# Transformer block: dilated and gated sparse attention, then a SiLU feed-forward

A Trainium2 kernel in Tile, and a series of changes to it. Each change is traced through the code, then its result is given.

The kernel projects the input, runs dilated heads and heads with compressed, selected and windowed branches, and then a gated feed-forward whose matrix products are formed from seven block products, `P1` to `P7`. Each fp32 operand of the projections and the feed-forward products is split into a high part, written by ScalarE, and a low part, written by VectorE, and three matmuls accumulate into PSUM. `tick` advances by one half unit: it runs the weight splits booked in `turns`, issues loads, and then runs the deferred steps in `lag` that are due. Weights arrive in `raw` and `rawx` tiles counted by `free`; hidden terms are stored to `scr` and fetched back into `term` one chunk at a time. The order of the code on each engine, the tile dependencies and the slots of each tag order the work.

## The inputs

The reference program's inputs, by name, type and shape:

~~~text
x: float32 [1, 512, 2048]
norm1_g: float32 [1, 2048]
w_in: float32 [1, 2048, 5656]
cmp_pe_k: float32 [1, 32, 128]
cmp_w1_k: float32 [1, 4096, 256]
cmp_w2_k: float32 [1, 256, 128]
cmp_pe_v: float32 [1, 32, 128]
cmp_w1_v: float32 [1, 4096, 256]
cmp_w2_v: float32 [1, 256, 128]
grp_norm_a: float32 [1, 1024]
grp_norm_b: float32 [1, 1024]
w_out: float32 [1, 2048, 2048]
norm2_g: float32 [1, 2048]
w_gate: float32 [1, 2048, 5632]
w_up: float32 [1, 2048, 5632]
w_down: float32 [1, 5632, 2048]
final_g: float32 [2048]
~~~

## The kernel

This version passes the check below. Parts that the changes do not touch are left out, as marked.

~~~python
import math
from collections import deque
from contextlib import ExitStack
import numpy as np
import concourse.bass as bass
import concourse.tile as tile
from concourse import mybir
from concourse._compat import with_exitstack
F32 = mybir.dt.float32
F32R = mybir.dt.float32r
AF = mybir.ActivationFunctionType
OP = mybir.AluOpType
S = 512
D = 2048
KB = D // 128
HD = 128
NH = 8
FF = 5632
FB = FF // 128
PH = 4
PAIRS = 20
NCH = PAIRS // PH
FC = 2 * PAIRS
PASS2 = tuple(8 * b + a for a in range(8) for b in range(2))
EPS = 1e-6
BIG = 1e30
TWO = 2
AHEAD = (1, 2)
CLOSE = (1, 2, 3, 4)
OFF_QA, OFF_KA, OFF_VA, OFF_QB = 0, 1024, 2048, 3072
OFF_KC, OFF_VC, OFF_KS, OFF_VS, OFF_KW, OFF_VW, OFF_G = 4096, 4352, 4608, 4864, 5120, 5376, 5632
SM_G1, SM_G2, SM_GF, SM_GA, SM_GB, SM_PK, SM_PV = 0, 16, 32, 48, 56, 64, 96
NSM = 128
NCMP = 31
MH, ML, WH, WL = 32, 32, 16, 16
W1_AFTER = {"ks": (0, 0), "kw": (0, 3), "vs": (4, 3), "vw": (3, 3)}
def plan():
    p = [("c", u) for u in range(8)]
    n = 0
    for name in ("ks", "kw", "vs", "vw"):
        for half in range(2):
            p.append(("in", name, 0, half))
            for _ in range(W1_AFTER[name][half]):
                p.append(("w1", n))
                n += 1
    for j in range(NH):
        if j == 4:
            for name in ("ks", "kw", "vs", "vw"):
                for half in range(2):
                    p.append(("in", name, 1, half))
        for name in ("qb", "qa", "ka", "va"):
            for half in range(2):
                p.append(("in", name, j, half))
    for half in (1, 0):
        p += [("out", nb, half) for nb in (range(KB) if half else PASS2)]
    p += [("quad", f, q) for f in range(FB) for q in range(4)]
    p += [("dq", c, m, q) for c in range(NCH) for m in range(4) for q in range(4)]
    return p
IN_OFF = {"ks": OFF_KS, "kw": OFF_KW, "vs": OFF_VS, "vw": OFF_VW, "qb": OFF_QB, "qa": OFF_QA,
          "ka": OFF_KA, "va": OFF_VA}
@with_exitstack
def block_kernel(ctx: ExitStack, tc: tile.TileContext, xt, wst, wdn, smalls, wg, w2c, bias, ident_in, out):
    nc = tc.nc
    ctx.enter_context(tc.manual_schedule())
    units = plan()
    pe, act, dve, pool_e, sp = nc.tensor, nc.scalar, nc.vector, nc.gpsimd, nc.sync
    base = ctx.enter_context(tc.tile_pool(name="base", bufs=1))
    wp = ctx.enter_context(tc.tile_pool(name="wp", bufs=1))
    ps = ctx.enter_context(tc.tile_pool(name="ps", bufs=1, space=bass.MemoryType.PSUM))
    scp = ctx.enter_context(tc.tile_pool(name="scp", bufs=1, space=bass.MemoryType.DRAM))
    def placed(pool, n, at, **kw):
        return pool.tile([128, n + 64], F32R, **kw)[:, at:at + n]
    sm = base.tile([128, NSM], F32, name="sm")
    ident = base.tile([128, 128], F32, name="ident")
    ones = base.tile([128, 128], F32, name="ones")
    slot = {x: base.tile([128, KB * S + 64], F32R, name="a" + x) for x in "hl"}
# ... lines 77 to 80 left out
    warm = ps.tile([128, 512], F32, tag="misc", name="warm")
    for _ in range(12):
        pe.matmul(warm[:, :128], ones, ones, start=True, stop=True)
    raws = {}
    state = {"load": 0, "split": 0}
    LA = 4
    free = {"raw": LA, "rawx": 0}
    tag_of = {}
    n_units = next(u for u, d in enumerate(units) if d[0] == "quad")
    loads = [(u, wst[u], None) for u in range(n_units)]
    for u in range(n_units, len(units), 4):
        a11, a21, a22, a12 = (wst[u + q] for q in range(4))
        loads += [((u, "A11"), a11, None), ((u, "Y"), a21, a22), ((u, "A12"), a12, None), ((u, "X"), a21, a11),
                  ((u, "A22"), a22, None)]
    loads += [(("fin", k), wdn[2 * k:2 * k + 2].rearrange("n p c -> p n c"), None) for k in range(KB // 2)]
    pools = {"raw": wp}
    def load_to(n):
        while state["load"] < min(n, len(loads)):
            tag = max(free, key=lambda t: (free[t], t))
            if not free[tag]:
                return
            free[tag] -= 1
            key, src, more = loads[state["load"]]
            t = pools[tag].tile([128, 1024], F32, tag=tag, name="raw", bufs=LA if tag == "raw" else 2)
            if key in (0, 1):
                for k in range(2):
                    c = slice(512 * k, 512 * k + 512)
                    sp.dma_start(t[:, c], src[:, c])
            elif len(src.shape) == 3:
                sp.dma_start(t.rearrange("p (n c) -> p n c", n=2), src)
            else:
                sp.dma_start(t, src)
            if more is not None:
                pool_e.dma_start(t, more, accum_op=OP.add)
            raws[key] = t
            tag_of[key] = tag
            state["load"] += 1
    def release(key):
        del raws[key]
        free[tag_of[key]] += 1
    late = {}
    lag = deque()
    ring = {}
    def wsplit(n, even):
        if n not in ring:
            ring.pop(n - 3, None)
            ring[n] = wp.tile([128, 2048 + 64], F32R, tag="w", name="w", bufs=3)
        at = MH if even else WH
        return ring[n][:, at:at + 1024], ring[n][:, at + 1024:at + 2048]
    class Job:
        def __init__(self, src, n=None, part=None, prep=None, load=None, dst=None, even=False, done=(), width=1024):
            self.src, self.n, self.part, self.prep, self.load, self.dst = src, n, part, prep, load, dst
            self.even, self.done, self.width = even, done, width
        def first(self):
            if self.load:
                self.load()
            if self.dst:
                self.h, self.l = self.dst()
            else:
                self.h, self.l = wsplit(self.n, self.even)
                if self.part is not None:
                    c = slice(512 * self.part, 512 * self.part + 512)
                    self.h, self.l = self.h[:, c], self.l[:, c]
            act.activation(self.h, self.src(), AF.Copy)
        def second(self):
            dve.tensor_tensor(self.l, self.src(), self.h.bitcast(F32), op=OP.subtract)
            for key in self.done:
                release(key)
    def half_of(u, k):
        return lambda: raws[u][:, 512 * k:512 * k + 512]
    jobs = []
    for u, d in enumerate(units[:n_units]):
        for k in range(2):
            jobs.append(Job(half_of(u, k), load=lambda u=u: load_to(u + 1), even=True, done=(u,) if k else ()))
    n_plain = len(jobs)
    k = 2 * units.index(("out", 0, 1))
# ... lines 157 to 159 left out
    def split_to(n):
        while state["split"] < min(n + 1, n_plain + 1):
            i = state["split"]
            if i < n_plain:
                jobs[i].first()
            if i:
                jobs[i - 1].second()
            state["split"] += 1
    wide = {}
    turns = {}
    def mm3(o, wh, wl, mh, ml, start, stop):
        pe.matmul(o, wh, mh, start=start, stop=False)
        pe.matmul(o, wh, ml, start=False, stop=False)
        pe.matmul(o, wl, mh, start=False, stop=stop)
    pos = {"half": 0}
    side_hook = [lambda: None]
    def tick():
        i = pos["half"]
        pos["half"] += 1
        if i < n_plain:
            split_to(i + (AHEAD[i] if i < len(AHEAD) else 3))
        for f in turns.pop(i, ()):
            f()
        load_to(i // 2 + LA + (2 if i // 2 + LA + 2 > n_units else 0) if i < n_plain else len(loads))
        while lag and lag[0][0] <= i:
            lag.popleft()[1]()
        return i
    def next_half():
        i = tick()
        j = jobs[i] if i < n_plain else wide[i]
        return j.h, j.l
    def later(n, f):
        i = len(lag)
        while i and lag[i - 1][0] > pos["half"] + n:
            i -= 1
        lag.insert(i, (pos["half"] + n, f))
    def flush():
        while lag:
            lag.popleft()[1]()
    def run_unit(subs):
        for k in range(0, len(subs), 4):
            h, l = next_half()
            for s in range(4):
                o, mh, ml, st, sp_ = subs[k + s]
                mm3(o, h[:, 128 * s:128 * s + 128], l[:, 128 * s:128 * s + 128], mh, ml, st, sp_)
                if s % 2:
                    side_hook[0]()
    class Rsqrt:
        def __init__(self, cols, width, eps=None):
            nt = len(cols)
            p = ps.tile([128, 512], F32, tag="misc", name="prs")
# ... lines 211 to 213 left out
            rs = base.tile([128, 8, 8], F32, tag="rs", name="rs", bufs=2)
            self.rs = rs
            self.v, self.y, self.z = v, y, z = rs[:, 0, :nt], rs[:, 1, :nt], rs[:, 2, :nt]
            if eps is None:
                dve.tensor_scalar(v, p[:, :32 * nt:32], 1.0 / width, EPS, op0=OP.mult, op1=OP.add)
            else:
                dve.scalar_tensor_tensor(v, p[:, :32 * nt:32], 1.0 / width, eps, op0=OP.mult, op1=OP.add)
            act.activation(y, v, AF.Sqrt)
            dve.reciprocal(y, y)
            dve.scalar_tensor_tensor(z, y, -0.5, v, op0=OP.mult, op1=OP.mult)
            dve.tensor_tensor(z, z, y, op=OP.mult)
            dve.scalar_tensor_tensor(y, z, 1.5, y, op0=OP.add, op1=OP.mult)
        def invert(self):
            dve.tensor_tensor(self.z, self.v, self.y, op=OP.mult)
            dve.tensor_scalar(self.v, self.v, EPS, None, op0=OP.mult)
    class Spread:
        def __init__(self, col, on_act=False):
            self.n = col.shape[-1]
            self.r = base.tile([128, 512], F32, tag="r", name="r", bufs=2)
            for t in range(self.n):
                r = self.r[:, 128 * t:128 * t + 128]
                if on_act:
                    act.activation(r, ident, AF.Copy, scale=col[:, t:t + 1])
                else:
                    dve.tensor_scalar(r, ident, col[:, t:t + 1], None, op0=OP.mult)
        def __call__(self, copy=True, tag="misc", bufs=1):
            pb = ps.tile([128, 512], F32, tag=tag, name="prb", bufs=bufs)
            for t in range(self.n):
                c = slice(128 * t, 128 * t + 128)
                pe.matmul(pb[:, c], ones, self.r[:, c], start=True, stop=True)
            if not copy:
                return pb
            act.activation(self.r[:, :128 * self.n], pb[:, :128 * self.n], AF.Copy)
            return self.r
    def tokens(*accs):
        return [[a[:, 128 * t:128 * t + 128] for a in accs] for t in range(accs[0].shape[-1] // 128)]
    def split_act(i, src, gain):
        act.activation(ah[:, i, :], src, AF.Copy, scale=gain)
        dve.scalar_tensor_tensor(al[:, i, :], src, gain, ah[:, i, :].bitcast(F32), op0=OP.mult,
                                 op1=OP.subtract)
    attn = ExitStack()
    ap_ = attn.enter_context(tc.tile_pool(name="attn", bufs=1))
    osb = ap_.tile([128, KB, S], F32, name="osb")
    gates = ap_.tile([128, 4, 32], F32, name="gates")[:, :, :24]
    kc = ap_.tile([128, 64], F32, name="kc")
    acc = ap_.tile([128, 2, S], F32, name="acc")
    cmp_ = ExitStack()
    cp = cmp_.enter_context(tc.tile_pool(name="cmp", bufs=1))
    kvs = cp.tile([128, 2, 2, 16, 2, 2, 32], F32R, name="kvs")
    wgt = cp.tile([128, KB, 24], F32, name="wgt")
    wgs = cp.tile([128, KB, 2, 24], F32R, name="wgs")
# ... lines 265 to 268 left out
    def tmp(name="tmp"):
        return ap_.tile([128, S], F32, tag="tmp", name=name, bufs=3)
    act.dma_start(sm, smalls)
    xc = {}
    def load_x(k):
        t = tmp("xc")
        sp.dma_start(t, xt[k])
        xc[k] = t
# ... lines 277 to 279 left out
    pc = [ps.tile([128, 512], F32, tag=t, name="pc", bufs=2) for t in ("proj", "proj", "sc", "sc")]
    def square(k, x):
        t = acc[:, 0, :] if k == 0 else cp.tile([128, S], F32, tag="ku", name="xsq", bufs=2)
        act.activation(t, x, AF.Square)
        if k:
            dve.tensor_tensor(acc[:, 0, :], acc[:, 0, :], t, op=OP.add)
# ... lines 286 to 301 left out
    pg = ps.tile([128, 512], F32, tag="o", name="pg")
# ... lines 303 to 309 left out
    def kv_low():
        if pend:
            l, u, h = pend.pop()
            dve.tensor_tensor(l, u, h.bitcast(F32), op=OP.subtract)
    def kv_part(s, g, v):
# ... lines 315 to 321 left out
        u = cp.tile([128, S], F32, tag="ku", name="ku", bufs=2)
# ... lines 323 to 336 left out
    def task():
        (tasks.popleft() if tasks else kv_low)()
    side_hook[0] = task
    gated = []
    def gates_in():
        gated.append(tmp())
        dve.tensor_tensor(gated[0][:48, :], pg[:48, :], r1[:48, :], op=OP.mult)
    tasks.insert(2, gates_in)
    def gates_out():
        t = gated[0]
        p = ps.tile([128, 4, 128], F32, tag="misc", name="pgt")
        for b in range(4):
            pe.transpose(p[:, b, :48], t[:48, 128 * b:128 * b + 128], ident[:48, :48])
        act.activation(gates, p[:, :, :24], AF.Copy)
        dve.tensor_tensor(gates, gates, p[:, :, 24:48], op=OP.add)
        act.activation(gates, gates, AF.Sigmoid)
    hid = {}
    def w1_unit(n):
        s, i = divmod(n, 8)
        if n == 0:
            hid[0] = ps.tile([128, 512], F32, tag="t", name="phid", bufs=2)
            hid[1] = ps.tile([128, 512], F32, tag="t", name="phid", bufs=2)
# ... lines 359 to 370 left out
    def compressed(s):
        pt = ps.tile([128, 512], F32, tag="misc", name="phidt")
# ... lines 373 to 386 left out
        p2 = ps.tile([128, 512], F32, tag="misc", name="pcmp")
# ... lines 388 to 400 left out
    def in_unit(p, half):
        run_unit([(p, ah[:, 8 * half + k, :], al[:, 8 * half + k, :], half == 0 and k == 0,
                   half == 1 and k == 7) for k in range(8)])
    def kvq(tag):
        return ap_ if tag[1] in "sw" else late["pool"]
    def evac(p, tag, scale=None, keep=False):
        t = tmp()
        if scale is None:
            dve.tensor_tensor(t, p, r1, op=OP.mult)
        else:
            dve.scalar_tensor_tensor(t, p, scale, r1, op0=OP.mult, op1=OP.mult)
        ph, pl = (MH, ML) if tag[0] == "k" else (WH, WL)
        h = placed(kvq(tag), S, ph, tag=tag + "h", name=tag + "h")
        l = placed(kvq(tag), S, pl, tag=tag + "l", name=tag + "l")
        act.activation(h, t, AF.Copy)
        dve.tensor_tensor(l, t, h.bitcast(F32), op=OP.subtract)
        return (h, l, t) if keep else (h, l)
    def evac_v(p):
        t = tmp()
        dve.tensor_tensor(t, p, r1, op=OP.mult)
        return t
    def v_turn(t, tag):
        p = ps.tile([128, 512], F32, tag="misc", name="pv")
        for b in range(4):
            pe.transpose(p[:, 128 * b:128 * b + 128], t[:, 128 * b:128 * b + 128], ident)
        h = placed(kvq(tag), S, WH, tag=tag + "h", name=tag + "h")
        l = placed(kvq(tag), S, WL, tag=tag + "l", name=tag + "l")
        act.activation(h, p, AF.Copy)
        dve.tensor_tensor(l, p, h.bitcast(F32), op=OP.subtract)
        return (h, l)
    SCALE = -1.0 / math.sqrt(HD)
    def load_bias(i):
        b = late["pool"].tile([128, 640], F32, tag="bias", name="bias", bufs=2)
        sp.dma_start(b, bias[i])
        return b
    class Att:
        def __init__(self, kind, q, k, v, bias_t, gate, o, first, last, done=None):
            self.kind, self.q, self.k, self.v, self.bias = kind, q, k, v, bias_t
            self.gate, self.o, self.first, self.last, self.done = gate, o, first, last, done
            self.e = {}
            self.s_steps = [self.cmp_s] if kind == "cmp" else [lambda: self.s([3]), lambda: self.s([2]),
                                                               lambda: self.s([1, 0])]
            self.t_steps = [self.cmp_t, self.cmp_pv] if kind == "cmp" else [
                lambda: self.t([3]), lambda: self.t([2]), lambda: self.t([1, 0]), self.pv]
        def scale_rows(self, e, den, t, guard):
            if guard:
                dve.tensor_scalar(den, den, 1e-30, None, op0=OP.max)
            dve.reciprocal(den, den)
            if self.gate is None:
                dve.tensor_scalar(e, e, den, None, op0=OP.mult)
            else:
                dve.tensor_scalar(e, e, den, gates[:, t, self.gate:self.gate + 1], op0=OP.mult, op1=OP.mult)
        def s(self, tiles):
            p = ps.tile([128, 512], F32, tag="sc", name="psc", bufs=2)
            e = late["pool"].tile([128, 128 * sum(t + 1 for t in tiles)], F32, tag=f"e{tiles[0]}", name="e")
            st = late["pool"].tile([128, 4], F32, tag="st", name="st", bufs=4)
# ... lines 457 to 477 left out
        def t(self, tiles):
            p = ps.tile([128, 512], F32, tag="t", name="pt", bufs=2)
# ... lines 480 to 493 left out
        def pv(self):
            vh, vl = self.v()
            if self.first:
                self.o["p"] = ps.tile([128, 512], F32, tag="o", name="po")
# ... lines 498 to 507 left out
        def cmp_s(self):
            p = ps.tile([128, 512], F32, tag="sc", name="psc", bufs=2)
            e = late["pool"].tile([128, 4, 32], F32, tag="ec", name="ec")
            e3 = late["e3"]
            st = late["pool"].tile([128, 16], F32, tag="stc", name="stc", bufs=2)
# ... lines 513 to 527 left out
        def cmp_t(self):
            p = ps.tile([128, 512], F32, tag="t", name="pt", bufs=2)
            for t in range(4):
                pe.transpose(p[:96, 128 * t:128 * t + 128], late["e3"][:, t, :, :], ident)
            src = p.rearrange("p (b q) -> p b q", q=128)
            act.activation(et_h[:96, 0:4, :], src[:96], AF.Copy)
            dve.tensor_tensor(et_h[64:96, 0:4, :], src[64:96], et_h[64:96, 0:4, :].bitcast(F32), op=OP.subtract)
        def cmp_pv(self):
            self.o["p"] = ps.tile([128, 512], F32, tag="o", name="po")
            pe.matmul(self.o["p"], self.v(), et_h[:96, 0:4, :], start=True, stop=False)
# ... lines 538 to 540 left out
    SLACK = 2
# ... lines 542 to 582 left out
    def idle():
        return not queue and cur["s"] is None and cur["t"] is None and not cur["ready"]
    class V:
        def __init__(self, x=None):
            self.x = x
        def ready(self):
            return self.x is not None
        def __call__(self):
            return self.x
    first_acc = {0: True, 1: True}
    def head_done(i, grp):
        def f(p):
            act.activation(osb[:, i, :], p, AF.Copy)
            a = acc[:, grp, :]
            if first_acc[grp]:
                act.activation(a, p, AF.Square)
                first_acc[grp] = False
            else:
                t = tmp("osq")
                act.activation(t, p, AF.Square)
                pool_e.tensor_tensor(a, a, t, op=OP.add)
        return f
    def proj_block(upto=None):
        return ps.tile([128, 512], F32, tag="proj", name="pp", bufs=2)
    kv = {}
    n1 = 0
    def kv_group(g, w1):
        nonlocal n1
        for name in ("ks", "kw", "vs", "vw"):
# ... lines 612 to 627 left out
            else:
                kv[name] = V()
                t = evac_v(p)
                queue.append(lambda t=t, name=name, v=kv[name]: setattr(v, "x", v_turn(t, name)))
    kv_group(0, True)
    cmp_.close()
    late["pool"] = attn.enter_context(tc.tile_pool(name="attn2", bufs=1))
    et_h = placed(late["pool"], 13 * 128, MH, name="et_h").rearrange("p (a b) -> p a b", b=128)
    et_l = placed(late["pool"], 13 * 128, ML, name="et_l").rearrange("p (a b) -> p a b", b=128)
    late["e3"] = late["pool"].tile([128, 4, 3, 32], F32, name="ecs")
# ... lines 638 to 640 left out
    for _ in range(2):
        queue.appendleft(lambda: next(comp[1], None))
    side_hook[0] = step
    for j in range(NH):
# ... lines 645 to 650 left out
        for half in range(2):
            in_unit(p, half)
        q = evac(p, "qb", SCALE, True)
        o = {}
        queue.append(Att("cmp", q, kc[:, 32 * g:32 * g + 32],
                         V(et_h[:96, 7 + 3 * g, :]), bb, 3 * j, o, True, False))
        queue.append(Att("sel", q, kv["ks"], kv["vs"], bb, 3 * j + 1, o, False, False))
        queue.append(Att("win", q, kv["kw"], kv["vw"], bb, 3 * j + 2, o, False, True, head_done(8 + j, 1)))
        p = proj_block()
        for half in range(2):
# ... lines 661 to 666 left out
        v = V()
        queue.append(Att("dil", q, k, v, ba, None, {}, True, True, head_done(j, 0)))
        p = proj_block()
        for half in range(2):
            in_unit(p, half)
            if j == NH - 1 and half == 0:
                cur["late"] = 1
                for i in range(8):
                    later(i // 2, lambda i=i: split_act(i, osb[:, 8 + i, :], sm[:, SM_GB + i:SM_GB + i + 1]))
        t = evac_v(p)
        queue.append(lambda t=t, v=v: setattr(v, "x", v_turn(t, "va")))
    ORDER0 = ("P1", "P5", "P2", "P7", "P4", "P6", "P3")
    ORDER = ("P1", "P5", "P6", "P2", "P7", "P3", "P4")
    def at(i, f):
        turns.setdefault(i, []).append(f)
    def quad_jobs(u, order, even):
        def raw(k):
            return lambda: raws[u, k]
        def comb(k):
            def f():
                dve.tensor_tensor(raws[u, "Y"], raws[u, "Y"], raws[u, k], op=OP.add)
                release((u, k))
            return f
        r = {"P1": Job(raw("A11"), even=even), "P5": Job(raw("Y")), "P6": Job(raw("Y"), prep=comb("A11")),
             "P2": Job(raw("A12")), "P7": Job(raw("X"), done=((u, "X"),)),
             "P3": Job(raw("Y"), prep=comb("A12"), done=((u, "Y"),)), "P4": Job(raw("A22"), done=((u, "A22"),))}
        return [r[p] for p in order]
    def kept(nb):
        def f():
            t, n = ("B11", "T1", "B21", "T4", "")[nb // 2 % 5], nb % 2 + (2 if nb > 9 else 0)
            return tuple(slot[t + x][:, WH + 512 * n:WH + 512 * n + 512] for x in "hl")
        return f
    sched = [("g", f, 0) for f in range(FB)] + [("d", c, m) for c in range(NCH) for m in range(4)]
    now_at = n_plain
    for i, (kind, f, m) in enumerate(sched):
        for job in quad_jobs(n_units + 4 * i, ORDER if i else ORDER0, i in (1, 2) or i % 8 == 5):
            job.n = now_at // 2
            wide[now_at] = job
            at(now_at - 4, job.first)
            at(now_at - 3, job.second)
            if job.prep:
                at(now_at - 5, job.prep)
            now_at += 2
    for i in turns:
        if i % 2:
            turns[i].sort(key=lambda f: f.__name__ != "second")
    for nb in range(KB):
        job = wide[now_at] = Job(lambda nb=nb: raws["fin", nb // 2][:, 512 * (nb % 2):512 * (nb % 2) + 512],
                                 dst=kept(nb), done=(("fin", nb // 2),) if nb % 2 else ())
        at(now_at - 4, job.first)
        at(now_at - 3, job.second)
        now_at += 1
    def out_unit(half, tag="proj"):
        p = ps.tile([128, 512], F32, tag=tag, name="pab", bufs=2)
        c = 8 - 8 * half
        run_unit([(p, ah[:, c + k, :], al[:, c + k, :], k == 0, k == 7) for k in range(8)])
        return p
    rest = {}
    def close_attention():
        side_hook[0] = lambda: None
        def norms():
            r = rest["r"] = Rsqrt(tokens(acc[:, 0, :]) + tokens(acc[:, 1, :]), NH * HD)
            r.invert()
        def turn_a():
            rest["a"] = Spread(rest["r"].z[:, :4])
        def turn_q():
            r = rest["r"]
            rest["a"] = rest["a"](False, "o")
            dve.tensor_tensor(r.z[:, 4:], r.y[:, 4:], r.z[:, :4], op=OP.mult)
            rest["q"] = Spread(r.z[:, 4:])
        def close():
            rest["q"] = rest["q"]()
            attn.close()
            ffn = rest["ffn"] = ctx.enter_context(tc.tile_pool(name="ffn", bufs=1))
            for name in ("B11", "T1", "B21", "T4"):
                for x in "hl":
                    slot[name + x] = ffn.tile([128, 2048 + 64], F32R, name=name + x)
                term[name] = tuple(slot[name + x][:, at:at + 2048].rearrange("p (a b) -> p a b", b=256)
                                   for x, at in (("h", MH), ("l", ML)))
            rest["hs"] = ffn.tile([128, KB, S], F32, name="hs")
            pools["rawx"] = ffn
            free["rawx"] = 2
            for nb in range(KB):
                sp.dma_start(rest["hs"][:, nb, :], xt[nb])
            for nb, p in pab:
                later(nb // 2, lambda nb=nb, p=p: add_b(nb, p))
        for i in range(8):
            later(i // 2, lambda i=i: split_act(8 + i, osb[:, i, :], sm[:, SM_GA + i:SM_GA + i + 1]))
        for n, f in zip(CLOSE, (norms, turn_a, turn_q, close)):
            later(n, f)
    def last_steps():
        step()
        if idle():
            close_attention()
    def add_b(nb, p):
        h = rest["hs"][:, nb, :]
        dve.tensor_tensor(h, h, rest["a"], op=OP.mult)
        dve.tensor_tensor(p, p, rest["q"], op=OP.mult)
        dve.tensor_tensor(h, h, p, op=OP.add)
# ... lines 766 to 768 left out
    first = [ps.tile([128, 512], F32, tag="proj", name="pab", bufs=2) for _ in range(2)]
# ... lines 770 to 783 left out
    def ft(name="ft"):
        return ffn.tile([128, S], F32, tag="ft", name=name, bufs=2)
    sacc = ft("sacc")
    LO, HI = slice(0, 256), slice(256, 512)
    def gain2(nb):
        return sm[:, SM_G2 + nb:SM_G2 + nb + 1]
    def high(name, n, src, gain=1.0):
        act.activation(term[name][0][:, n, :], src, AF.Copy, scale=gain)
    def low(name, n, src, gain=None):
        h, l = (a[:, n, :] for a in term[name])
        if gain is None:
            dve.tensor_tensor(l, src, h.bitcast(F32), op=OP.subtract)
        else:
            dve.scalar_tensor_tensor(l, src, gain, h.bitcast(F32), op0=OP.mult, op1=OP.subtract)
    def terms(nb):
        h, k, n = hs[:, nb, :], hs[:, nb % 8, :], nb % 8
        g, gk = gain2(nb), gain2(nb % 8)
        sq = ps.tile([128, S], F32, tag="sc", name="sq", bufs=2)
        t = ps.tile([128, S], F32, tag="t", name="tm", bufs=2)
        def stt(o, a, b, op):
            dve.scalar_tensor_tensor(o, a, b, t[:, LO] if op != OP.bypass else t[:, HI], op0=OP.mult, op1=op)
        def sums():
            if nb:
                dve.tensor_tensor(sacc, sacc, sq, op=OP.add)
        def squares():
            act.activation(sq if nb else sacc, h, AF.Square)
        if nb < 8:
            def s1():
                dve.tensor_tensor(t[:, LO], h[:, LO], h[:, HI], op=OP.subtract)
                squares()
                high("B11", n, h[:, LO], g)
                high("T1", n, t[:, LO], g)
            def s2():
                sums()
                low("B11", n, h[:, LO], g)
                low("T1", n, t[:, LO], g)
            return [s1, s2]
        def s1():
            squares()
            act.activation(t[:, LO], k[:, HI], AF.Copy, scale=gk)
            high("B21", n, h[:, LO], g)
        def s2():
            dve.scalar_tensor_tensor(t[:, LO], h[:, HI], g, t[:, LO], op0=OP.mult, op1=OP.subtract)
            sums()
            low("B21", n, h[:, LO], g)
            high("T3", n, t[:, LO])
        def s3():
            dve.scalar_tensor_tensor(t[:, HI], k[:, LO], gk, t[:, LO], op0=OP.mult, op1=OP.add)
            low("T3", n, t[:, LO])
            high("T2", n, t[:, HI], -1.0)
        def s4():
            dve.scalar_tensor_tensor(t[:, LO], h[:, LO], g, t[:, HI], op0=OP.mult, op1=OP.subtract)
            low("T2", n, t[:, HI], -1.0)
            high("T4", n, t[:, LO], -1.0)
        def s5():
            low("T4", n, t[:, LO], -1.0)
        return [s1, s2, s3, s4, s5]
    for i in range(KB):
        nb = PASS2[i]
        p = out_unit(0)
        later(0, lambda nb=nb, p=p: dve.tensor_tensor(hs[:, nb, :], hs[:, nb, :], p, op=OP.add))
        for i, f in enumerate(terms(nb)):
            later(i + 1, f)
    for n in range(8):
        later(4 + n, lambda n=n: high("B22", n, hs[:, 8 + n, HI], gain2(8 + n)))
        later(5 + n, lambda n=n: low("B22", n, hs[:, 8 + n, HI], gain2(8 + n)))
    OPERAND = {"P1": "B11", "P2": "B21", "P3": "B22", "P4": "T4", "P5": "T1", "P6": "T2", "P7": "T3"}
    BANK = {"P1": "E", "P6": "E", "P7": "E", "P4": "E", "P5": "F", "P3": "F", "P2": "G"}
    TAG = {"E": "proj", "F": "sc", "G": "t"}
    BANK0 = {"P1": ("a", "proj"), "P2": ("a", "proj"), "P7": ("P7", "proj"), "P5": ("P5", "o"), "P4": ("P4", "sc"),
             "P6": ("P6", "sc"), "P3": ("P3", "t")}
    st = {}
    def mm(o, wh, wl, mh, ml, start, stop):
        pe.matmul(o, wh, mh, start=start, stop=False, skip_group_check=True)
        pe.matmul(o, wh, ml, start=False, stop=False, skip_group_check=True)
        pe.matmul(o, wl, mh, start=False, stop=stop, skip_group_check=True)
    def product(kind, f, m, name):
        if kind == "g" and not f:
            key, tag = BANK0[name]
        else:
            key = BANK[name]
            tag = TAG[key]
        new = name in ("P1", "P5", "P2") or (key == name)
        if new and not (name == "P2" and key == "a"):
            st[key] = ps.tile([128, 512], F32, tag=tag, name=key, bufs=1 if tag == "o" else 2)
        else:
            new = False
        p = st[key]
        th, tl = term[OPERAND[name]]
        for k in range(2):
            i = tick()
            job = wide[i - k]
            for s in range(4):
                c = slice(512 * k + 128 * s, 512 * k + 128 * s + 128)
                n = 4 * k + s if kind == "g" else 4 * ((f + 1) % 2) + s
                o = p[:, 256 * k:256 * k + 256] if kind == "d" else p[:, :256]
                mm(o, job.h[:, c], job.l[:, c], th[:, n, :], tl[:, n, :], new and k == 0 and s == 0, k == 1 and s == 3)
    def add(o, a, b):
        dve.tensor_tensor(o, a, b, op=OP.add)
    def sub(o, a, b):
        dve.tensor_tensor(o, a, b, op=OP.subtract)
    stage = [a[:, 12:16, :].rearrange("p a b -> p (a b)") for a in (ah, al)]
    scr = [scp.tile([128, 14 * 1024], F32, name=f"scr{c}") for c in range(NCH)]
    def st_high(k, n, src):
        act.activation(stage[0][:, 256 * k:256 * k + 256 * n], src, AF.Copy)
    def st_low(k, n, src):
        c = slice(256 * k, 256 * k + 256 * n)
        dve.tensor_tensor(stage[1][:, c], src, stage[0][:, c].bitcast(F32), op=OP.subtract)
    def stt(o, a, b):
        dve.scalar_tensor_tensor(o, a, -1.0, b, op0=OP.mult, op1=OP.subtract)
    def store(i):
        for x in range(2):
            d = scr[i // PH].rearrange("p (x n s c) -> p x n s c", x=2, n=7, s=PH)[:, x, :, i % PH, :]
            sp.dma_start(d, stage[x][:, :1792].bitcast(F32).rearrange("p (n c) -> p n c", c=256))
    NAMES = ("B11", "T1", "B21", "B22", "T2", "T3", "T4")
    def fetch(c, name, x):
        k = 7 * x + NAMES.index(name)
        n = 4 * ((c + 1) % 2)
        sp.dma_start(term[name][x][:, n:n + 4, :].bitcast(F32), scr[c][:, 1024 * k:1024 * k + 1024].rearrange("p (a b) -> p a b", b=256))
    def pair_terms(f, u):
        def even1():
            st["v"] = ps.tile([128, 512], F32, tag="o", name="v")
            act.activation(st["v"][:, HI], u[:, HI], AF.Copy)
        def even2():
            sub(u[:, HI], u[:, LO], u[:, HI])
            st_high(0, 2, u)
        def even3():
            act.activation(st["v"][:, LO], u[:, HI], AF.Copy)
            st_low(0, 2, u)
        def odd1():
            st_high(2, 2, u)
            v = st["v"]
            sub(v[:, HI], u[:, HI], v[:, HI])
            stt(v[:, LO], v[:, LO], u[:, HI])
        def odd2():
            st_low(2, 2, u)
            v = st["v"]
            st_high(4, 2, v)
            stt(u[:, LO], v[:, LO], u[:, LO])
        def odd3():
            st_high(6, 1, u[:, LO])
            st_low(4, 2, st["v"])
            st_low(6, 1, u[:, LO])
        for i, g in enumerate((odd1, odd2, odd3) if f % 2 else (even1, even2, even3)):
            later(i, g)
        if f % 2:
            later(5, lambda: store(f // 2))
    def hidden(f, u):
        h, l = ah[:, 12 + f % PH, :], al[:, 12 + f % PH, :]
        later(0, lambda: act.activation(h, u, AF.Copy, scale=-1.0))
        later(1, lambda: dve.scalar_tensor_tensor(l, u, -1.0, h.bitcast(F32), op0=OP.mult, op1=OP.subtract))
    def gate(f, name):
        p = {k: st[k] for k in "EFG" if k in st}
        def x(k):
            return p[k][:, :256]
        def g1():
            st["g"] = ft()
            act.activation(st["g"][:, LO], x("E"), AF.Copy)
        def g5():
            st["u"] = ft()
            act.activation(st["u"][:, HI], x("F"), AF.Copy)
        def g6():
            act.activation(st["g"][:, HI], x("E"), AF.Copy)
        def g2():
            add(st["g"][:, LO], st["g"][:, LO], x("G"))
        def g7():
            add(st["u"][:, HI], st["u"][:, HI], x("E"))
        def g3():
            g = st["g"]
            add(g[:, HI], g[:, HI], x("F"))
            dve.tensor_tensor(g, g, st["r2"], op=OP.mult)
            act.activation(g, g, AF.Silu)
            later(0, lambda: dve.tensor_tensor(st["u"][:, HI], st["u"][:, HI], g[:, HI], op=OP.mult))
        def g4():
            dve.tensor_tensor(st["u"][:, LO], x("E"), st["g"][:, LO], op=OP.mult)
        later(0, {"P1": g1, "P5": g5, "P6": g6, "P2": g2, "P7": g7, "P3": g3, "P4": g4}[name])
        if name == "P4":
            later(0, lambda: after_gate(f))
    def after_gate(f):
        (pair_terms if f < FC else hidden)(f, st["u"])
    def gate0(name):
        p = dict(st)
        def x(k):
            return p[k][:, :256]
        def g1():
            st["g"] = ft()
            act.activation(st["g"][:, LO], x("a"), AF.Copy)
        def g6():
            g, u = st["g"], st["u"]
            add(g[:, HI], g[:, LO], x("P6"))
            dve.tensor_tensor(g[:, LO], x("a"), st["r2"][:, LO], op=OP.mult)
            add(u[:, LO], g[:, HI], x("P7"))
            add(u[:, HI], u[:, LO], x("P5"))
            add(u[:, LO], u[:, LO], x("P4"))
            add(g[:, HI], g[:, HI], x("P5"))
        def g3():
            g, u = st["g"], st["u"]
            add(g[:, HI], g[:, HI], x("P3"))
            dve.tensor_tensor(g[:, HI], g[:, HI], st["r2"][:, HI], op=OP.mult)
            act.activation(g, g, AF.Silu)
            later(0, lambda: (dve.tensor_tensor(u, u, g, op=OP.mult), after_gate(0)))
        if name in ("P1", "P6", "P3"):
            later(1 if name == "P6" else 0, {"P1": g1, "P6": g6, "P3": g3}[name])
    def down(m, name):
        p = {k: st[k].rearrange("p (a b) -> p a b", b=256) for k in "EFG" if k in st}
        n1, n2 = slice(2 * m, 2 * m + 2), slice(8 + 2 * m, 10 + 2 * m)
        n, c, op = {"P1": (n1, LO, sub), "P5": (n2, HI, add), "P6": (n1, HI, sub), "P2": (n1, LO, sub),
                    "P7": (n2, HI, add), "P3": (n1, HI, sub), "P4": (n2, LO, add)}[name]
        h = hs[:, n, c]
        later(0, lambda: op(h, h, p[BANK[name]]))
    def scale_in(nb):
        dve.tensor_tensor(hs[:, nb, :], hs[:, nb, :], st["inv"], op=OP.mult)
    for kind, f, m in sched:
        order = ORDER if kind == "d" or f else ORDER0
        for i, name in enumerate(order):
            product(kind, f, m, name)
            if kind == "d":
                down(m, name)
                k = 7 * m + i
                if k % 2 and f + 1 < NCH:
                    later(1, lambda c=f + 1, k=k: fetch(c, OPERAND[ORDER[k // 4]], k // 2 % 2))
            elif f:
                gate(f, name)
                if f <= KB and name == "P2":
                    later(1, lambda nb=f - 1: scale_in(nb))
                if f == FB - 1:
                    for x in range(2):
                        later(x, lambda name=name, x=x: fetch(0, OPERAND[name], x))
            else:
                if name == "P7":
                    r = st["rs2"] = Rsqrt(tokens(sacc), D, rab.v[:, :4])
                    r.invert()
                    dve.tensor_tensor(r.z, r.z, rab.y[:, :4], op=OP.mult)
                    later(1, lambda r=r: st.update(inv=Spread(r.z, True), r2=Spread(r.y)))
                if name == "P6":
                    st["inv"] = st["inv"](False)
                    act.activation(st["rs2"].rs[:, 7, :1], ones[:, :1], AF.Silu)
                    st["r2"] = st["r2"](tag="t", bufs=2)
                    st["u"] = ft()
                gate0(name)
    def last():
        todo = deque()
        sacc = ft("sacc")
        sqt = ft("sqt")
        eps = st["rs2"].v
        w = {}
        sq = deque()
        def scaled(r, nb, n, th):
            h = hs[:, nb:nb + n, (LO, HI)[th]]
            o = h
            if th:
                if nb % 4 == 0:
                    st["o"] = wp.tile([128, 1024], F32, tag="raw", name="scaled", bufs=LA)
                o = st["o"].rearrange("p (a b) -> p a b", b=256)[:, nb % 4:nb % 4 + n, :]
            dve.tensor_tensor(o, h, r[:, None, :256].to_broadcast([128, n, 256]), op=OP.mult)
            sp.dma_start(out[th, :, nb:nb + n, :], o)
        def square(nb, th):
            c = (LO, HI)[th]
            h = hs[:, nb, c]
            if nb == 0:
                act.activation(sacc[:, c], h, AF.Square)
            else:
                t = sqt[:, (LO, HI)[nb % 2]]
                act.activation(t, h, AF.Square)
                if nb < KB - 1:
                    (dve if nb > 12 else pool_e).tensor_tensor(sacc[:, c], sacc[:, c], t, op=OP.add)
            act.activation(h, h, AF.Copy, scale=sm[:, SM_GF + nb:SM_GF + nb + 1])
        r = None
        for th in range(2):
            c = (LO, HI)[th]
            for nb in range(KB):
                p = ps.tile([128, 512], F32, tag=("proj", "sc", "t")[nb % 3], name="pl", bufs=2)
                if not th:
                    w[nb] = next_half()
                wh, wl = w[nb]
                for i in range(PH):
                    mm3(p[:, :256], wh[:, 128 * i:128 * i + 128], wl[:, 128 * i:128 * i + 128],
                        ah[:, 12 + i, c], al[:, 12 + i, c], i == 0, i == PH - 1)
                if th and nb == 3:
                    r = Rsqrt(tokens(sacc[:, LO], sqt[:, HI]), D, eps[:, :2])
                h = hs[:, nb, c]
                for _ in range((1, 0, 2)[(2, 4).index(nb) + 1 if th and nb in (2, 4) else 0]):
                    if sq:
                        square(*sq.popleft())
                dve.tensor_tensor(h, h, p[:, :256], op=OP.add)
                sq.append((nb, th))
                if th and nb == 4:
                    r = Spread(r.y)
                if th and nb == 5:
# ... lines 1073 to 1109 left out
    def cols(w, c, half):
        return w[1024 * half:1024 * half + 1024, c:c + 128].reshape(8, 128, 128).transpose(1, 0, 2)
# ... lines 1112 to 1140 left out
_OUT = (2, 128, KB, 256)
def kernel(**inputs):
# ... lines 1143 to 1148 left out
    for name, a in laid.items():
        arrays[f"in_{name}_dram"] = a
        args.append(nc.dram_tensor(f"in_{name}_dram", a.shape, mybir.dt.from_np(a.dtype),
                                   kind="ExternalInput").ap())
    args.append(nc.dram_tensor("out_0_dram", _OUT, F32, kind="ExternalOutput").ap())
# ... lines 1154 to 1160 left out
~~~

## The check

Each version is built for the chip and then run in the instruction-level simulator with its race detector on. The run must end, and the outputs must be finite and agree with the reference within bounds. A version can fail by a data race (a PSUM bank conflict among them), a semaphore race, a deadlock, NaN or inf, wrong values, a read of memory that it has not written, or a refusal by the build. The simulator fills memory that was never written with NaN and refuses most reads of bytes that still belong to an earlier tile. Tile gives a tile its slot at its first write; tiles of one tag take their slots in the order in which the code first writes them, while other ready work may be reordered; a deadlock over slots is found when the kernel is built.

## Change 1, to the kernel above

~~~diff
--- before.py
+++ after.py
@@ -21,6 +21,7 @@
 PAIRS = 20
 NCH = PAIRS // PH
 FC = 2 * PAIRS
+OWN = (FB - 1, FB)
 PASS2 = tuple(8 * b + a for a in range(8) for b in range(2))
 EPS = 1e-6
 BIG = 1e30
@@ -90,7 +91,7 @@
     loads = [(u, wst[u], None) for u in range(n_units)]
     for u in range(n_units, len(units), 4):
         a11, a21, a22, a12 = (wst[u + q] for q in range(4))
-        loads += [((u, "A11"), a11, None), ((u, "Y"), a21, a22), ((u, "A12"), a12, None), ((u, "X"), a21, a11),
+        loads += [((u, "A11"), a11, None), ((u, "Y"), a21, a22), ((u, "A12"), a12, None), ((u, "X"), a21, None if (u - n_units) // 4 in OWN else a11),
                   ((u, "A22"), a22, None)]
     loads += [(("fin", k), wdn[2 * k:2 * k + 2].rearrange("n p c -> p n c"), None) for k in range(KB // 2)]
     pools = {"raw": wp}
@@ -167,6 +168,7 @@
             state["split"] += 1
     wide = {}
     turns = {}
+    soon = {}
     def mm3(o, wh, wl, mh, ml, start, stop):
         pe.matmul(o, wh, mh, start=start, stop=False)
         pe.matmul(o, wh, ml, start=False, stop=False)
@@ -178,7 +180,7 @@
         pos["half"] += 1
         if i < n_plain:
             split_to(i + (AHEAD[i] if i < len(AHEAD) else 3))
-        for f in turns.pop(i, ()):
+        for f in soon.pop(i, []) + turns.pop(i, []):
             f()
         load_to(i // 2 + LA + (2 if i // 2 + LA + 2 > n_units else 0) if i < n_plain else len(loads))
         while lag and lag[0][0] <= i:
@@ -679,16 +681,17 @@
     ORDER = ("P1", "P5", "P6", "P2", "P7", "P3", "P4")
     def at(i, f):
         turns.setdefault(i, []).append(f)
-    def quad_jobs(u, order, even):
+    def quad_jobs(u, order, even, own):
         def raw(k):
             return lambda: raws[u, k]
-        def comb(k):
+        def comb(k, to="Y", last=True):
             def f():
-                dve.tensor_tensor(raws[u, "Y"], raws[u, "Y"], raws[u, k], op=OP.add)
-                release((u, k))
+                dve.tensor_tensor(raws[u, to], raws[u, to], raws[u, k], op=OP.add)
+                if last:
+                    release((u, k))
             return f
-        r = {"P1": Job(raw("A11"), even=even), "P5": Job(raw("Y")), "P6": Job(raw("Y"), prep=comb("A11")),
-             "P2": Job(raw("A12")), "P7": Job(raw("X"), done=((u, "X"),)),
+        r = {"P1": Job(raw("A11"), even=even), "P5": Job(raw("Y")), "P6": Job(raw("Y"), prep=comb("A11", last=not own)),
+             "P2": Job(raw("A12")), "P7": Job(raw("X"), prep=comb("A11", "X") if own else None, done=((u, "X"),)),
              "P3": Job(raw("Y"), prep=comb("A12"), done=((u, "Y"),)), "P4": Job(raw("A22"), done=((u, "A22"),))}
         return [r[p] for p in order]
     def kept(nb):
@@ -699,7 +702,7 @@
     sched = [("g", f, 0) for f in range(FB)] + [("d", c, m) for c in range(NCH) for m in range(4)]
     now_at = n_plain
     for i, (kind, f, m) in enumerate(sched):
-        for job in quad_jobs(n_units + 4 * i, ORDER if i else ORDER0, i in (1, 2) or i % 8 == 5):
+        for job in quad_jobs(n_units + 4 * i, ORDER if i else ORDER0, i == 2 or i % 4 == 1, i in OWN):
             job.n = now_at // 2
             wide[now_at] = job
             at(now_at - 4, job.first)
@@ -863,6 +866,8 @@
         else:
             key = BANK[name]
             tag = TAG[key]
+            if kind == "g" and f == 1:
+                tag = {"E": "t", "G": "proj"}.get(key, tag)
         new = name in ("P1", "P5", "P2") or (key == name)
         if new and not (name == "P2" and key == "a"):
             st[key] = ps.tile([128, 512], F32, tag=tag, name=key, bufs=1 if tag == "o" else 2)
@@ -956,7 +961,10 @@
             later(0, lambda: dve.tensor_tensor(st["u"][:, HI], st["u"][:, HI], g[:, HI], op=OP.mult))
         def g4():
             dve.tensor_tensor(st["u"][:, LO], x("E"), st["g"][:, LO], op=OP.mult)
-        later(0, {"P1": g1, "P5": g5, "P6": g6, "P2": g2, "P7": g7, "P3": g3, "P4": g4}[name])
+        if name in ("P1", "P5", "P6"):
+            soon.setdefault(pos["half"], []).append({"P1": g1, "P5": g5, "P6": g6}[name])
+        else:
+            later(0, {"P2": g2, "P7": g7, "P3": g3, "P4": g4}[name])
         if name == "P4":
             later(0, lambda: after_gate(f))
     def after_gate(f):
@@ -1000,8 +1008,13 @@
             if kind == "d":
                 down(m, name)
                 k = 7 * m + i
-                if k % 2 and f + 1 < NCH:
-                    later(1, lambda c=f + 1, k=k: fetch(c, OPERAND[ORDER[k // 4]], k // 2 % 2))
+                if f + 1 < NCH:
+                    if f:
+                        due = [k // 2] if k % 2 else []
+                    else:
+                        due = [n for n in range(14) if k == 7 + n * 3 // 2]
+                    for n in due:
+                        later(1, lambda c=f + 1, n=n: fetch(c, OPERAND[ORDER[n // 2]], n % 2))
             elif f:
                 gate(f, name)
                 if f <= KB and name == "P2":
~~~

For the two units in `OWN` this change adds `A11` into `X` on the Vector engine instead of by DMA, moves `g1`, `g5` and `g6` into `soon`, and changes offsets, bank tags at `f == 1` and some fetch times. Two things are to be checked: whether `A11` reaches `X` exactly once in each unit, and whether every use of an `ft` tile precedes the first write that reuses its slot.

`loads` tests `(u - n_units) // 4 in OWN` and `quad_jobs` receives `i in OWN`: the same index, 43 or 44. Those units load `X` as `a21` alone and add `A11` by `comb("A11", "X")`; all others keep the accumulating DMA and give `P7` no prep. `A11` enters `X` once in each unit.

Tag `ft` has two slots. Count ticks from unit 0's first product, two per product. Unit 0's `g3` runs at tick 14 and `after_gate(0)` at 15, which books `even1`, `even2`, `even3` in `lag` for 16, 17, 18. Unit 1's `g1` takes a slot at 16; unit 0's `u` holds the other. Unit 1's `P5` ends at 17, so `g5` runs at 18 from `soon`, which `tick` empties before `lag`.

`g5`'s ACT write needs a slot. Unit 1's `g` is kept until `g4`, and unit 0's `u` until `even3`, whose ACT copy of `u[:, HI]` stands behind `g5` in a strict FIFO. Neither slot comes free; splits behind `g5` release no raw tile, so loads stop too.

Verdict: it deadlocks.

Result: the version deadlocked.

~~~text
DeadlockException: Deadlock detected!
Tile raw_7512 (needed by I-7513, InstDMACopy from kernel.py::113) is waiting for a slot of tag 'rawx' of pool 'ffn' (bufs=2); all of that tag's slots are held by raw_7228, raw_7267.
Tile ft_7492 (needed by I-7493, InstActivation from kernel.py::949) is waiting for a slot of tag 'ft' (without tag= or offset=, a tile's tag is its name) of pool 'ffn' (bufs=2); all of that tag's slots are held by ft_7386, ft_7459.
If the tiles on a line above must be live at the same time, raise bufs= for their tag or give some of them another tag.
  line 1167, in kernel: with tile.TileContext(nc) as tc:
~~~

## Change 2, to the kernel above

~~~diff
--- before.py
+++ after.py
@@ -21,6 +21,7 @@
 PAIRS = 20
 NCH = PAIRS // PH
 FC = 2 * PAIRS
+OWN = tuple(range(3, FB - 1, 2)) + (FB, FB + 1)
 PASS2 = tuple(8 * b + a for a in range(8) for b in range(2))
 EPS = 1e-6
 BIG = 1e30
@@ -90,8 +91,11 @@
     loads = [(u, wst[u], None) for u in range(n_units)]
     for u in range(n_units, len(units), 4):
         a11, a21, a22, a12 = (wst[u + q] for q in range(4))
-        loads += [((u, "A11"), a11, None), ((u, "Y"), a21, a22), ((u, "A12"), a12, None), ((u, "X"), a21, a11),
-                  ((u, "A22"), a22, None)]
+        own = (u - n_units) // 4 in OWN
+        four = {"A11": (a11, None), "Y": (a21, a22), "A12": (a12, None), "X": (a21, None if own else a11),
+                "A22": (a22, None)}
+        names = ("A11", "Y", "A12", "X", "A22") if own or u == n_units else ("Y", "A11", "X", "A12", "A22")
+        loads += [((u, k), *four[k]) for k in names]
     loads += [(("fin", k), wdn[2 * k:2 * k + 2].rearrange("n p c -> p n c"), None) for k in range(KB // 2)]
     pools = {"raw": wp}
     def load_to(n):
@@ -167,6 +171,7 @@
             state["split"] += 1
     wide = {}
     turns = {}
+    soon = {}
     def mm3(o, wh, wl, mh, ml, start, stop):
         pe.matmul(o, wh, mh, start=start, stop=False)
         pe.matmul(o, wh, ml, start=False, stop=False)
@@ -178,7 +183,7 @@
         pos["half"] += 1
         if i < n_plain:
             split_to(i + (AHEAD[i] if i < len(AHEAD) else 3))
-        for f in turns.pop(i, ()):
+        for f in soon.pop(i, []) + turns.pop(i, []):
             f()
         load_to(i // 2 + LA + (2 if i // 2 + LA + 2 > n_units else 0) if i < n_plain else len(loads))
         while lag and lag[0][0] <= i:
@@ -679,16 +684,17 @@
     ORDER = ("P1", "P5", "P6", "P2", "P7", "P3", "P4")
     def at(i, f):
         turns.setdefault(i, []).append(f)
-    def quad_jobs(u, order, even):
+    def quad_jobs(u, order, even, own):
         def raw(k):
             return lambda: raws[u, k]
-        def comb(k):
+        def comb(k, to="Y", last=True):
             def f():
-                dve.tensor_tensor(raws[u, "Y"], raws[u, "Y"], raws[u, k], op=OP.add)
-                release((u, k))
+                dve.tensor_tensor(raws[u, to], raws[u, to], raws[u, k], op=OP.add)
+                if last:
+                    release((u, k))
             return f
-        r = {"P1": Job(raw("A11"), even=even), "P5": Job(raw("Y")), "P6": Job(raw("Y"), prep=comb("A11")),
-             "P2": Job(raw("A12")), "P7": Job(raw("X"), done=((u, "X"),)),
+        r = {"P1": Job(raw("A11"), even=even), "P5": Job(raw("Y")), "P6": Job(raw("Y"), prep=comb("A11", last=not own)),
+             "P2": Job(raw("A12")), "P7": Job(raw("X"), prep=comb("A11", "X") if own else None, done=((u, "X"),)),
              "P3": Job(raw("Y"), prep=comb("A12"), done=((u, "Y"),)), "P4": Job(raw("A22"), done=((u, "A22"),))}
         return [r[p] for p in order]
     def kept(nb):
@@ -699,7 +705,7 @@
     sched = [("g", f, 0) for f in range(FB)] + [("d", c, m) for c in range(NCH) for m in range(4)]
     now_at = n_plain
     for i, (kind, f, m) in enumerate(sched):
-        for job in quad_jobs(n_units + 4 * i, ORDER if i else ORDER0, i in (1, 2) or i % 8 == 5):
+        for job in quad_jobs(n_units + 4 * i, ORDER if i else ORDER0, i in (1, 2) or i % 8 == 5, i in OWN):
             job.n = now_at // 2
             wide[now_at] = job
             at(now_at - 4, job.first)
@@ -863,6 +869,8 @@
         else:
             key = BANK[name]
             tag = TAG[key]
+            if kind == "g" and f == 1:
+                tag = {"E": "t", "G": "proj"}.get(key, tag)
         new = name in ("P1", "P5", "P2") or (key == name)
         if new and not (name == "P2" and key == "a"):
             st[key] = ps.tile([128, 512], F32, tag=tag, name=key, bufs=1 if tag == "o" else 2)
@@ -894,12 +902,12 @@
     def store(i):
         for x in range(2):
             d = scr[i // PH].rearrange("p (x n s c) -> p x n s c", x=2, n=7, s=PH)[:, x, :, i % PH, :]
-            sp.dma_start(d, stage[x][:, :1792].bitcast(F32).rearrange("p (n c) -> p n c", c=256))
+            act.dma_start(d, stage[x][:, :1792].bitcast(F32).rearrange("p (n c) -> p n c", c=256))
     NAMES = ("B11", "T1", "B21", "B22", "T2", "T3", "T4")
-    def fetch(c, name, x):
+    def fetch(c, name, x, queue=sp):
         k = 7 * x + NAMES.index(name)
         n = 4 * ((c + 1) % 2)
-        sp.dma_start(term[name][x][:, n:n + 4, :].bitcast(F32), scr[c][:, 1024 * k:1024 * k + 1024].rearrange("p (a b) -> p a b", b=256))
+        queue.dma_start(term[name][x][:, n:n + 4, :].bitcast(F32), scr[c][:, 1024 * k:1024 * k + 1024].rearrange("p (a b) -> p a b", b=256))
     def pair_terms(f, u):
         def even1():
             st["v"] = ps.tile([128, 512], F32, tag="o", name="v")
@@ -927,7 +935,7 @@
         for i, g in enumerate((odd1, odd2, odd3) if f % 2 else (even1, even2, even3)):
             later(i, g)
         if f % 2:
-            later(5, lambda: store(f // 2))
+            later(8, lambda: store(f // 2))
     def hidden(f, u):
         h, l = ah[:, 12 + f % PH, :], al[:, 12 + f % PH, :]
         later(0, lambda: act.activation(h, u, AF.Copy, scale=-1.0))
@@ -937,7 +945,7 @@
         def x(k):
             return p[k][:, :256]
         def g1():
-            st["g"] = ft()
+            st["g"] = ft() if f > 1 else base.tile([128, S], F32, tag="r", name="r", bufs=2)
             act.activation(st["g"][:, LO], x("E"), AF.Copy)
         def g5():
             st["u"] = ft()
@@ -956,7 +964,10 @@
             later(0, lambda: dve.tensor_tensor(st["u"][:, HI], st["u"][:, HI], g[:, HI], op=OP.mult))
         def g4():
             dve.tensor_tensor(st["u"][:, LO], x("E"), st["g"][:, LO], op=OP.mult)
-        later(0, {"P1": g1, "P5": g5, "P6": g6, "P2": g2, "P7": g7, "P3": g3, "P4": g4}[name])
+        if name in ("P1", "P5", "P6"):
+            soon.setdefault(pos["half"] + (3 if name == "P5" else 0), []).append({"P1": g1, "P5": g5, "P6": g6}[name])
+        else:
+            later(0, {"P2": g2, "P7": g7, "P3": g3, "P4": g4}[name])
         if name == "P4":
             later(0, lambda: after_gate(f))
     def after_gate(f):
~~~

This change adds `A11` into `X` on the Vector engine for units in `OWN`, reorders loads, runs `g1`, `g5` and `g6` from `soon`, delays `store` on another queue, and puts `g` of `f == 1` under tag `r`. Two things are to be checked: whether the `r` and `ft` slots are free when `g1` and `g5` first write them, and whether `A11` stays held until its last `comb`.

Tag `r` has two slots, filled in unit 0 by `inv=Spread(r.z, True)` and `r2=Spread(r.y)`. After `P6`, `st["inv"](False)` reads the first by `pe.matmul` and returns PSUM, so that slot has no reader left. Counting ticks from unit 0's first product, two per product, this precedes tick 12; unit 1's `g1` writes at 16. Of two `ft` slots, unit 0's `g` is last read at 15 and its `u` at 18. Unit 1's `g5` runs at 18 + 3 = 21. Where a later unit's last product ends at tick e − 1, its `g` is last read at e and its `u` by e + 3; the next `g1` and `g5` come at e + 2 and e + 7. A slot is free each time.

Let an `OWN` unit's first product be at b. `P6`'s `comb` at b − 1 has `last=False`; `P7`'s at b + 3 adds `A11` into `X` and only then releases it. Six raw slots serve five tiles, and the preceding unit's last release is at b − 5, so `X` is present.

Verdict: it passes the check.

Result: the version passed the check.

## Change 3, on top of change 2

~~~diff
--- before.py
+++ after.py
@@ -982,11 +982,15 @@
         def g6():
             g, u = st["g"], st["u"]
             add(g[:, HI], g[:, LO], x("P6"))
-            dve.tensor_tensor(g[:, LO], x("a"), st["r2"][:, LO], op=OP.mult)
             add(u[:, LO], g[:, HI], x("P7"))
-            add(u[:, HI], u[:, LO], x("P5"))
-            add(u[:, LO], u[:, LO], x("P4"))
-            add(g[:, HI], g[:, HI], x("P5"))
+            def more():
+                dve.tensor_tensor(g[:, LO], x("a"), st["r2"][:, LO], op=OP.mult)
+                add(u[:, HI], u[:, LO], x("P5"))
+            def rest():
+                add(u[:, LO], u[:, LO], x("P4"))
+                add(g[:, HI], g[:, HI], x("P5"))
+            later(0, more)
+            later(1, rest)
         def g3():
             g, u = st["g"], st["u"]
             add(g[:, HI], g[:, HI], x("P3"))
@@ -994,7 +998,7 @@
             act.activation(g, g, AF.Silu)
             later(0, lambda: (dve.tensor_tensor(u, u, g, op=OP.mult), after_gate(0)))
         if name in ("P1", "P6", "P3"):
-            later(1 if name == "P6" else 0, {"P1": g1, "P6": g6, "P3": g3}[name])
+            later({"P1": 0, "P6": 1, "P3": 2}[name], {"P1": g1, "P6": g6, "P3": g3}[name])
     def down(m, name):
         p = {k: st[k].rearrange("p (a b) -> p a b", b=256) for k in "EFG" if k in st}
         n1, n2 = slice(2 * m, 2 * m + 2), slice(8 + 2 * m, 10 + 2 * m)
@@ -1011,15 +1015,20 @@
             if kind == "d":
                 down(m, name)
                 k = 7 * m + i
-                if k % 2 and f + 1 < NCH:
-                    later(1, lambda c=f + 1, k=k: fetch(c, OPERAND[ORDER[k // 4]], k // 2 % 2))
+                if f + 1 < NCH:
+                    if f:
+                        due = [k // 2] if k % 2 else []
+                    else:
+                        due = [n for n in range(14) if k == 7 + n * 3 // 2]
+                    for n in due:
+                        later(1, lambda c=f + 1, n=n: fetch(c, OPERAND[ORDER[n // 2]], n % 2))
             elif f:
                 gate(f, name)
                 if f <= KB and name == "P2":
                     later(1, lambda nb=f - 1: scale_in(nb))
                 if f == FB - 1:
                     for x in range(2):
-                        later(x, lambda name=name, x=x: fetch(0, OPERAND[name], x))
+                        soon.setdefault(pos["half"], []).append(lambda name=name, x=x: fetch(0, OPERAND[name], x, act))
             else:
                 if name == "P7":
                     r = st["rs2"] = Rsqrt(tokens(sacc), D, rab.v[:, :4])
~~~

This change splits the sums in `g6` into `more` and `rest`, runs the first unit's `g3` two ticks later, respaces chunk 1's fetches and issues chunk 0's from `act` through `soon`. Two things are to be checked: whether `more` and `rest` finish before `g3` uses their sums, and whether `st["g"]` and `st["u"]` still name the first unit's tiles when `g3` reads them.

Count ticks from unit 0's first product, two per product. `g6` is due at 13; inside it `later(0, more)` gives 14 and `later(1, rest)` gives 15, and both close over unit 0's `g` and `u`. `P3` ends at tick 13, so `g3` is due at 14 + 2 = 16. Both sums are issued before it.

`g3` looks up `st["g"]` when it runs. Unit 1's `P1` takes ticks 14 and 15, and `gate` books its `g1` in `soon` for 16. `tick` empties `soon` before `lag`, so at 16 `g1` first sets `st["g"]` to a new `r` tile and writes only `[:, LO]`. `st["u"]` is still unit 0's, since unit 1's `g5` is due at 21.

`g3` then runs `add(g[:, HI], g[:, HI], x("P3"))` on unit 1's tile, whose upper half nothing has written. `r2` keeps the other `r` slot, so this one came from `inv`'s `Spread`, and the bytes read still belong to that tile. On a chip unit 0's gate would be wrong as well.

Verdict: it reads memory that it has not written, or goes out of bounds.

Result: the version read memory that it had not written, or went out of bounds.

~~~text
RuntimeError: Attempt to read data for sbuf tensor r_7455 (id: 689) accessed memory that's potentially conflicting with
  - r_7321 (line 237, id: 682)
~~~

## Change 4, on top of change 2

~~~diff
--- before.py
+++ after.py
@@ -980,15 +980,20 @@
             st["g"] = ft()
             act.activation(st["g"][:, LO], x("a"), AF.Copy)
         def g6():
+            st["g0"] = st["g"]
             g, u = st["g"], st["u"]
             add(g[:, HI], g[:, LO], x("P6"))
-            dve.tensor_tensor(g[:, LO], x("a"), st["r2"][:, LO], op=OP.mult)
             add(u[:, LO], g[:, HI], x("P7"))
-            add(u[:, HI], u[:, LO], x("P5"))
-            add(u[:, LO], u[:, LO], x("P4"))
-            add(g[:, HI], g[:, HI], x("P5"))
+            def more():
+                dve.tensor_tensor(g[:, LO], x("a"), st["r2"][:, LO], op=OP.mult)
+                add(u[:, HI], u[:, LO], x("P5"))
+            def rest():
+                add(u[:, LO], u[:, LO], x("P4"))
+                add(g[:, HI], g[:, HI], x("P5"))
+            later(0, more)
+            later(1, rest)
         def g3():
-            g, u = st["g"], st["u"]
+            g, u = st["g0"], st["u"]
             add(g[:, HI], g[:, HI], x("P3"))
             dve.tensor_tensor(g[:, HI], g[:, HI], st["r2"][:, HI], op=OP.mult)
             act.activation(g, g, AF.Silu)
@@ -1011,15 +1016,20 @@
             if kind == "d":
                 down(m, name)
                 k = 7 * m + i
-                if k % 2 and f + 1 < NCH:
-                    later(1, lambda c=f + 1, k=k: fetch(c, OPERAND[ORDER[k // 4]], k // 2 % 2))
+                if f + 1 < NCH:
+                    if f:
+                        due = [k // 2] if k % 2 else []
+                    else:
+                        due = [n for n in range(14) if k == 7 + n * 3 // 2]
+                    for n in due:
+                        later(1, lambda c=f + 1, n=n: fetch(c, OPERAND[ORDER[n // 2]], n % 2))
             elif f:
                 gate(f, name)
                 if f <= KB and name == "P2":
                     later(1, lambda nb=f - 1: scale_in(nb))
                 if f == FB - 1:
                     for x in range(2):
-                        later(x, lambda name=name, x=x: fetch(0, OPERAND[name], x))
+                        soon.setdefault(pos["half"], []).append(lambda name=name, x=x: fetch(0, OPERAND[name], x, act))
             else:
                 if name == "P7":
                     r = st["rs2"] = Rsqrt(tokens(sacc), D, rab.v[:, :4])
~~~

This change splits the sums in `g6` into deferred `more` and `rest`, keeps the first unit's tile as `st["g0"]` for `g3`, respaces chunk 1's fetches and issues chunk 0's from `act` through `soon`. Two things are to be checked: whether `g[:, HI]` holds all its terms when `g3` applies `Silu`, and whether each `fetch` into `term` follows the last product reading those rows.

Count ticks from unit 0's first product, two per product. `P6` ends at tick 11 and `later(1, ...)` books `g6` for 13. Inside it `pos["half"]` is 14, so `more` is due at 14 and `rest` at 15. `P3` ends at 13, and `g3`, still booked with 0, is due at 14, behind `more`.

At 14 `g[:, HI]` holds `P1` plus `P6`. `g3` adds `P3`, multiplies by `r2` and applies `Silu`. At 15 `rest` runs `add(g[:, HI], g[:, HI], x("P5"))`, so `P5` lands on the result of `Silu` instead of its argument. The multiply of `u` by `g`, booked for 15 after `rest`, uses that value. The dependencies keep this code order faithfully, and every byte read has been written; the hidden values of unit 0 are simply wrong for the upper 256 tokens.

Chunk 0's fetches replace rows 4 to 7 of an operand after its only product in unit 43. Chunk 1's replace rows 0 to 3 while chunk 0 reads 4 to 7. Both follow the last read.

Verdict: it gives wrong values.

Result: the version gave wrong values.

~~~text
output 0 (1, 512, 2048): relative error 9.400e-01 (under 2e-2 is asked for); farthest at (0, 389, 1047): -19.619281768798828 for 34.07135009765625
~~~

## Change 5, on top of change 2

~~~diff
--- before.py
+++ after.py
@@ -935,7 +935,7 @@
         for i, g in enumerate((odd1, odd2, odd3) if f % 2 else (even1, even2, even3)):
             later(i, g)
         if f % 2:
-            later(8, lambda: store(f // 2))
+            later(5, lambda: store(f // 2))
     def hidden(f, u):
         h, l = ah[:, 12 + f % PH, :], al[:, 12 + f % PH, :]
         later(0, lambda: act.activation(h, u, AF.Copy, scale=-1.0))
@@ -945,7 +945,7 @@
         def x(k):
             return p[k][:, :256]
         def g1():
-            st["g"] = ft() if f > 1 else base.tile([128, S], F32, tag="r", name="r", bufs=2)
+            st["g"] = ft()
             act.activation(st["g"][:, LO], x("E"), AF.Copy)
         def g5():
             st["u"] = ft()
@@ -980,21 +980,26 @@
             st["g"] = ft()
             act.activation(st["g"][:, LO], x("a"), AF.Copy)
         def g6():
+            st["g0"] = st["g"]
             g, u = st["g"], st["u"]
             add(g[:, HI], g[:, LO], x("P6"))
-            dve.tensor_tensor(g[:, LO], x("a"), st["r2"][:, LO], op=OP.mult)
             add(u[:, LO], g[:, HI], x("P7"))
-            add(u[:, HI], u[:, LO], x("P5"))
-            add(u[:, LO], u[:, LO], x("P4"))
-            add(g[:, HI], g[:, HI], x("P5"))
+            def more():
+                dve.tensor_tensor(g[:, LO], x("a"), st["r2"][:, LO], op=OP.mult)
+                add(u[:, HI], u[:, LO], x("P5"))
+            def rest():
+                add(u[:, LO], u[:, LO], x("P4"))
+                add(g[:, HI], g[:, HI], x("P5"))
+            later(0, more)
+            later(1, rest)
         def g3():
-            g, u = st["g"], st["u"]
+            g, u = st["g0"], st["u"]
             add(g[:, HI], g[:, HI], x("P3"))
             dve.tensor_tensor(g[:, HI], g[:, HI], st["r2"][:, HI], op=OP.mult)
             act.activation(g, g, AF.Silu)
             later(0, lambda: (dve.tensor_tensor(u, u, g, op=OP.mult), after_gate(0)))
         if name in ("P1", "P6", "P3"):
-            later(1 if name == "P6" else 0, {"P1": g1, "P6": g6, "P3": g3}[name])
+            later({"P1": 0, "P6": 1, "P3": 2}[name], {"P1": g1, "P6": g6, "P3": g3}[name])
     def down(m, name):
         p = {k: st[k].rearrange("p (a b) -> p a b", b=256) for k in "EFG" if k in st}
         n1, n2 = slice(2 * m, 2 * m + 2), slice(8 + 2 * m, 10 + 2 * m)
@@ -1011,15 +1016,20 @@
             if kind == "d":
                 down(m, name)
                 k = 7 * m + i
-                if k % 2 and f + 1 < NCH:
-                    later(1, lambda c=f + 1, k=k: fetch(c, OPERAND[ORDER[k // 4]], k // 2 % 2))
+                if f + 1 < NCH:
+                    if f:
+                        due = [k // 2] if k % 2 else []
+                    else:
+                        due = [n for n in range(14) if k == 7 + n * 3 // 2]
+                    for n in due:
+                        later(1, lambda c=f + 1, n=n: fetch(c, OPERAND[ORDER[n // 2]], n % 2))
             elif f:
                 gate(f, name)
                 if f <= KB and name == "P2":
                     later(1, lambda nb=f - 1: scale_in(nb))
                 if f == FB - 1:
                     for x in range(2):
-                        later(x, lambda name=name, x=x: fetch(0, OPERAND[name], x))
+                        soon.setdefault(pos["half"], []).append(lambda name=name, x=x: fetch(0, OPERAND[name], x, act))
             else:
                 if name == "P7":
                     r = st["rs2"] = Rsqrt(tokens(sacc), D, rab.v[:, :4])
~~~

This change defers part of `g6` to `more` and `rest`, runs `g3` two ticks later on `st["g0"]`, allocates `g` of `f == 1` with `ft()`, stores earlier, and retimes fetches. Two things are to be checked: whether the first unit's last use of `st["g0"]` precedes the `g1` write that needs an `ft` slot, and whether `rest` completes `g[:, HI]` before `g3` reads it.

Tag `ft` has two slots. Count ticks from unit 0's first product, two per product. Unit 0's `g` takes a slot at tick 2 and its `u` the other at 13, in `g6`. `P3` ends at 13, so `g3` is due at 14 + 2 = 16, and the multiply of `u` by `g` at 17; `even1` to `even3` read `u` at 18 to 20.

Unit 1's `P1` ends at 15, so its `g1` runs at 16 from `soon`, ahead of everything in `lag`. It now calls `ft()`, and its ACT copy needs a third tile. `st["g0"]` is held until `g3`'s `Silu`, an ACT instruction behind that copy in a strict FIFO, and the multiply after it. Unit 0's `u` waits for the same multiply and for `even3`. Neither slot comes free. The weight splits behind `g1` on ACT never run, so raw tiles stay held and loads wait too.

`more` is due at 14 and `rest` at 15, so `g[:, HI]` is complete in code order before `g3`; the circle forms at the slots.

Verdict: it deadlocks.

Result: the version deadlocked.

~~~text
DeadlockException: Deadlock detected!
Tile ft_7455 (needed by I-7456, InstActivation from kernel.py::949) is waiting for a slot of tag 'ft' (without tag= or offset=, a tile's tag is its name) of pool 'ffn' (bufs=2); all of that tag's slots are held by ft_7176, ft_7387.
Tile raw_7506 (needed by I-7507, InstDMACopy from kernel.py::116) is waiting for a slot of tag 'rawx' of pool 'ffn' (bufs=2); all of that tag's slots are held by raw_7228, raw_7267.
If the tiles on a line above must be live at the same time, raise bufs= for their tag or give some of them another tag.
  line 1175, in kernel: with tile.TileContext(nc) as tc:
~~~
